# Attention scores for a head pair computed on two 64-row TensorE tiles, with PSUM pools re-divided and the scratch of related helpers moved

A Trainium2 kernel in Tile, reviewed for correctness before it was run.

## The reference

~~~python
import jax, jax.numpy as jnp
from jax import lax
import numpy as np
D_MODEL = 1024
BATCH = 1
SEQ = 2048
DEPTH = 2
CHUNK = 64
MIX_WIDTH = D_MODEL
ATT_HEADS = 8
ATT_HEAD_DIM = 64
ATT_WIDTH = ATT_HEADS * ATT_HEAD_DIM
LEFT_CHUNKS = 8
BAND = (LEFT_CHUNKS + 1) * CHUNK
REL_CLIP = 256
RET_HEADS = 4
RET_HEAD_DIM = 128
RET_WIDTH = RET_HEADS * RET_HEAD_DIM
SPLIT_WIDTHS = (ATT_WIDTH, ATT_WIDTH, ATT_WIDTH, ATT_WIDTH,
                RET_WIDTH, RET_WIDTH, RET_WIDTH, RET_WIDTH)
IN_WIDTH = sum(SPLIT_WIDTHS)
EPS = 1e-6
ROPE_BASE = 10000.0
NEG_INF = -1e30
kernel_name = "hybrid_chunked_attn_retention"
def rms_norm(x, gain=None):
    xf = x.astype(jnp.float32)
    y = xf * lax.rsqrt(jnp.mean(xf * xf, axis=-1, keepdims=True) + EPS)
    if gain is not None:
        y = y * gain.astype(jnp.float32)
    return y.astype(x.dtype)
def rotary_tables(positions, dim):
    inv_freq = 1.0 / (ROPE_BASE ** jnp.linspace(0.0, 1.0, dim // 2, dtype=jnp.float32))
    ang = positions.astype(jnp.float32)[:, None] * inv_freq[None, :]
    return jnp.cos(ang), jnp.sin(ang)
def apply_rotary(t, cos, sin):
    t1, t2 = jnp.split(t, 2, axis=-1)
    c = cos[None, :, None, :]
    s = sin[None, :, None, :]
    return jnp.concatenate([t1 * c - t2 * s, t1 * s + t2 * c], axis=-1)
def chunked_rel_attention(q, k, v, rel_bias):
    b, s, h, dh = q.shape
    nc = s // CHUNK
    qc = q.astype(jnp.float32).reshape(b, nc, CHUNK, h, dh)
    pad = ((0, 0), (LEFT_CHUNKS * CHUNK, 0), (0, 0), (0, 0))
    kp = jnp.pad(k.astype(jnp.float32), pad).reshape(b, nc + LEFT_CHUNKS, CHUNK, h, dh)
    vp = jnp.pad(v.astype(jnp.float32), pad).reshape(b, nc + LEFT_CHUNKS, CHUNK, h, dh)
    kb = jnp.concatenate([kp[:, j:j + nc] for j in range(LEFT_CHUNKS + 1)], axis=2)
    vb = jnp.concatenate([vp[:, j:j + nc] for j in range(LEFT_CHUNKS + 1)], axis=2)
    scores = jnp.einsum("bnqhd,bnkhd->bnhqk", qc, kb) * (dh ** -0.5)
    q_off = jnp.arange(CHUNK)[:, None] + LEFT_CHUNKS * CHUNK
    k_off = jnp.arange(BAND)[None, :]
    dist = q_off - k_off
    bias = rel_bias.astype(jnp.float32)[:, jnp.clip(dist, -REL_CLIP, REL_CLIP) + REL_CLIP]
    key_pos = (jnp.arange(nc)[:, None] - LEFT_CHUNKS) * CHUNK + k_off
    valid = (key_pos >= 0)[None, :, None, None, :]
    scores = jnp.where(valid, scores + bias[None, None], NEG_INF)
    p = jax.nn.softmax(scores, axis=-1)
    out = jnp.einsum("bnhqk,bnkhd->bnqhd", p, vb)
    return out.reshape(b, s, h * dh)
def chunkwise_retention(q, k, v, cos, sin):
    b, s, h, dk = q.shape
    dv = v.shape[-1]
    nc = s // CHUNK
    q = apply_rotary(q.astype(jnp.float32), cos, sin)
    k = apply_rotary(k.astype(jnp.float32), cos, sin) * (dk ** -0.5)
    v = v.astype(jnp.float32)
    log_g = jnp.log1p(-jnp.exp2(-5.0 - jnp.arange(h, dtype=jnp.float32)))
    idx = jnp.arange(CHUNK, dtype=jnp.float32)
    intra_decay = jnp.exp(jnp.abs(idx[:, None] - idx[None, :])[None] * log_g[:, None, None])
    k_decay = jnp.exp((CHUNK - 1 - idx)[None, :] * log_g[:, None])
    q_decay = jnp.exp((idx + 1.0)[None, :] * log_g[:, None])
    chunk_decay = jnp.exp(CHUNK * log_g)
    qc = q.reshape(b, nc, CHUNK, h, dk)
    kc = k.reshape(b, nc, CHUNK, h, dk)
    vc = v.reshape(b, nc, CHUNK, h, dv)
    att = jnp.einsum("bnihd,bnjhd->bnhij", qc, kc) * intra_decay[None, None]
    o_intra = jnp.einsum("bnhij,bnjhe->bnihe", att, vc)
    kv = jnp.einsum("bnjhd,hj,bnjhe->bnhde", kc, k_decay, vc)
    def step(state, kv_n):
        return state * chunk_decay[None, :, None, None] + kv_n, state
    _, states = lax.scan(step, jnp.zeros((b, h, dk, dv), jnp.float32), jnp.moveaxis(kv, 1, 0))
    states = jnp.moveaxis(states, 0, 1)
    o_inter = jnp.einsum("bnihd,hi,bnhde->bnihe", qc, q_decay, states)
    o = rms_norm(o_intra + o_inter)
    return o.reshape(b, s, h * dv)
def hybrid_layer(x, norm_gain, w_in, w_out, rel_bias, cos, sin):
    b, s, _ = x.shape
    hn = rms_norm(x, norm_gain)
    proj = hn @ w_in.astype(hn.dtype)
    cuts = list(np.cumsum(SPLIT_WIDTHS)[:-1])
    aq, ak, av, ag, rq, rk, rv, rg = jnp.split(proj, cuts, axis=-1)
    ya = chunked_rel_attention(aq.reshape(b, s, ATT_HEADS, ATT_HEAD_DIM),
                               ak.reshape(b, s, ATT_HEADS, ATT_HEAD_DIM),
                               av.reshape(b, s, ATT_HEADS, ATT_HEAD_DIM), rel_bias)
    yr = chunkwise_retention(rq.reshape(b, s, RET_HEADS, RET_HEAD_DIM),
                             rk.reshape(b, s, RET_HEADS, RET_HEAD_DIM),
                             rv.reshape(b, s, RET_HEADS, RET_HEAD_DIM), cos, sin)
    y = jnp.concatenate([ya * jax.nn.silu(ag.astype(jnp.float32)),
                         yr * jax.nn.silu(rg.astype(jnp.float32))], axis=-1).astype(x.dtype)
    return x + y @ w_out.astype(x.dtype)
def setup_inputs(seed: int = 0) -> dict:
    key = jax.random.key(seed)
    kx, kg, ki, ko, kb, kf = jax.random.split(key, 6)
    x = jax.random.normal(kx, (BATCH, SEQ, D_MODEL), jnp.float32)
    positions = jnp.arange(SEQ, dtype=jnp.int32)
    norm_gain = 1.0 + 0.02 * jax.random.normal(kg, (DEPTH, D_MODEL), jnp.float32)
    w_in = jax.random.normal(ki, (DEPTH, D_MODEL, IN_WIDTH), jnp.float32) * D_MODEL ** -0.5
    w_out = jax.random.normal(ko, (DEPTH, MIX_WIDTH, D_MODEL), jnp.float32) * MIX_WIDTH ** -0.5
    rel_bias = 0.1 * jax.random.normal(kb, (DEPTH, ATT_HEADS, 2 * REL_CLIP + 1), jnp.float32)
    final_gain = 1.0 + 0.02 * jax.random.normal(kf, (D_MODEL,), jnp.float32)
    return {"x": x, "positions": positions, "norm_gain": norm_gain, "w_in": w_in,
            "w_out": w_out, "rel_bias": rel_bias, "final_gain": final_gain}
def reference(x, positions, norm_gain, w_in, w_out, rel_bias, final_gain):
    cos, sin = rotary_tables(positions, RET_HEAD_DIM)
    for layer in range(DEPTH):
        x = hybrid_layer(x, norm_gain[layer], w_in[layer], w_out[layer], rel_bias[layer], cos, sin)
    return rms_norm(x, final_gain)
_drawn_inputs = setup_inputs
def setup_inputs(seed=0):
    import zlib
    import numpy as np
    out = dict(_drawn_inputs(seed))
    spreads = {}
    factors = {'rel_bias': 8.0, 'final_gain': 2.703}
    for name, (base, spread) in spreads.items():
        noise = np.random.default_rng([zlib.crc32(name.encode()), seed]).standard_normal(out[name].shape)
        drawn = base * np.exp(spread * noise) if base else spread * noise
        out[name] = __import__('jax').numpy.asarray(drawn.astype(out[name].dtype))
    for name, factor in factors.items():
        out[name] = (out[name] * factor).astype(out[name].dtype)
    return out
~~~

## The kernel before

This version passed the check below.

Parts that the change does not touch are left out, as marked.

~~~python
from contextlib import ExitStack
import concourse.bass as bass
import concourse.tile as tile
from concourse import mybir
from concourse.masks import make_identity
from concourse._compat import with_exitstack
F16 = mybir.dt.float16
BF16 = mybir.dt.bfloat16
F32 = mybir.dt.float32
I32 = mybir.dt.int32
AF = mybir.ActivationFunctionType
ALU = mybir.AluOpType
AX = mybir.AxisListType
PSUM = bass.MemoryType.PSUM
DRAM = bass.MemoryType.DRAM
P = 128
EPS = 1e-6
HALF_PI = 1.5707963267948966
RELW = 767
NEG = -1e20
LN_PSC = 10 * 0.6931471805599453
@with_exitstack
def hybrid_trunk(ctx: ExitStack, tc: tile.TileContext, x, pos, gain, gcol, w_in, w_out, rel, fgain,
                 invf, dmask, dcol, out):
    nc = tc.nc
    SEQ, D = x.shape
    DEPTH = w_in.shape[0]
    KT = D // P
    NT = SEQ // P
    NS = SEQ // 512
    NSW = 4
    act, dve, pool, pe, sp = nc.scalar, nc.vector, nc.gpsimd, nc.tensor, nc.sync
    E = mybir.EngineType
    ctx.enter_context(tc.manual_schedule(engines={E.PE, E.Activation, E.DVE, E.Pool}))
    cp = ctx.enter_context(tc.tile_pool(name="cp", bufs=1))
    b1 = ctx.enter_context(tc.tile_pool(name="b1", bufs=1))
    b2 = ctx.enter_context(tc.tile_pool(name="b2", bufs=2))
    b3 = ctx.enter_context(tc.tile_pool(name="b3", bufs=3))
    hp = ctx.enter_context(tc.tile_pool(name="hp", bufs=NS))
    w4 = ctx.enter_context(tc.tile_pool(name="w4", bufs=3))
    gp = ctx.enter_context(tc.tile_pool(name="gp", bufs=5))
    dp = ctx.enter_context(tc.tile_pool(name="dp", bufs=1, space=DRAM))
    psD = ctx.enter_context(tc.tile_pool(name="psD", bufs=2, space=PSUM))
    psS = ctx.enter_context(tc.tile_pool(name="psS", bufs=1, space=PSUM))
    psR = ctx.enter_context(tc.tile_pool(name="psR", bufs=4, space=PSUM))
    quarter = cp.tile([P, 1], F32, tag="warm", name="quarter")
    pool.memset(quarter, HALF_PI)
    rdc = cp.tile([P, 4], F32, tag="rdc", name="rdc")
    act.activation(rdc[:, 0:1], quarter, AF.Sin)
    ones = cp.tile([P, 1], BF16, tag="ones", name="ones")
    pool.memset(ones, 1.0)
    ident = cp.tile([P, P], F32, tag="ident", name="ident")
    make_identity(nc, ident)
    mhalf = cp.tile([P, 1], F32, tag="mhalf", name="mhalf")
    pool.memset(mhalf, -0.5)
    invf_sb = cp.tile([P, 1], F32, tag="invf", name="invf_sb")
    gsb = cp.tile([P, DEPTH * KT], F32, tag="gsb", name="gsb")
    dcs = cp.tile([P, 12], F32, tag="dcs", name="dcs")
    y_d = [dp.tile([P, D], F32, tag=f"y_d{t}", name=f"y_d{t}") for t in range(NT)]
    x_d = [dp.tile([P, D], F32, tag=f"x_d{t}", name=f"x_d{t}") for t in range(NT)]
    tab_d = [dp.tile([2, P, 512], F32, tag=f"tab{n}", name=f"tab{n}") for n in range(NS)]
    TWO_PI = 6.283185307179586
    P1 = TWO_PI * 4096.0
    PA, PB, PC, PD = 25600.0, 134.0, 1.921875, 84.0 / 16384.0
    PE_ = P1 - PA - PB - PC - PD
    QA = 6.28125
    QB = round((TWO_PI - QA) * 2.0 ** 21) / 2.0 ** 21
    QC = TWO_PI - QA - QB
    MAGIC = 12582912.0
    PI_CL = 3.14159250259399414
    def tables(ns, wk):
        ang, k, r, k2 = wk
        pi = k2.bitcast(I32)
        for i, n in enumerate(ns):
            src = pos[n * 512:(n + 1) * 512].rearrange("(h c) -> h c", h=2)[None].to_broadcast([64, 2, 256])
            sp.dma_start(pi[:, i * 256:(i + 1) * 256], src)
        yield
        def mulsub(dst, kk, c):
            dve.scalar_tensor_tensor(out=dst, in0=kk, scalar=-c, in1=dst, op0=ALU.mult, op1=ALU.add)
        def rnd(dst, src, mul):
            dve.tensor_scalar(dst, src, mul, MAGIC, op0=ALU.mult, op1=ALU.add)
            dve.tensor_scalar(dst, dst, -MAGIC, None, op0=ALU.add)
        act.activation(ang, pi, AF.Copy, scale=invf_sb[:, 0:1])
        yield
        rnd(k, ang, 1.0 / P1)
# ... lines 86 to 114 left out
    TAB_STEPS = 18
    class St:
        pass
    def norm_scale(sq, nm, ig=None, k=14):
        e = b2.tile([P, 1], I32, tag="p2e", name=f"e{nm}")
        s = b2.tile([P, 1], I32, tag="p2s", name=f"s{nm}", bufs=8)
        i = b2.tile([P, 1], I32, tag="p2i", name=f"i{nm}", bufs=12)
# ... lines 122 to 128 left out
    def gain_load(l):
        g = gains.setdefault(l, St())
        g.b = cp.tile([P, D], F32, tag="gb", name=f"gb{l}")
        sp.dma_start(g.b, gain[l:l + 1, :].to_broadcast([P, D]))
    def gain_scale(l):
        g = gains.setdefault(l, St())
        small = lambda tag, w=1, t=F32: b2.tile([P, w], t, tag=tag, name=f"{tag}{l}", bufs=1)
# ... lines 136 to 142 left out
        g.i = b2.tile([P, 1], F32, tag="gi", name=f"gi{l}")
# ... lines 144 to 155 left out
        g.m = b2.tile([P, 1], F32, tag="gm", name=f"gm{l}")
        g.e = b2.tile([P, 1], F32, tag="ge", name=f"ge{l}")
        g.s = b2.tile([P, 1], I32, tag="gv", name=f"gv{l}", bufs=1)
# ... lines 159 to 164 left out
    def mul_cols(tag, a, b, c, nm, bufs=3):
        t_ = b2.tile([P, 1], F32, tag=tag, name=f"{tag}{nm}", bufs=bufs)
# ... lines 167 to 172 left out
    def squares(xt, nm, junk):
        ss = b2.tile([P, 1], F32, tag="ss", name=f"ss{nm}", bufs=4)
        act.activation(junk, xt, AF.Square, accum_out=ss)
        return ss
    def rms_of(ss, m, e, nm):
        dve.tensor_scalar(ss, ss, m, e, op0=ALU.mult, op1=ALU.add)
        rs = b2.tile([P, 1], F32, tag="rs", name=f"rs{nm}", bufs=4)
        pool.tensor_tensor(rs, ss, mhalf, op=ALU.pow)
        return rs
    def hT_of(l, n):
        if (l, n) not in hT:
            hT[l, n] = (hp.tile([P, KT, 512], F16, tag="hTh", name=f"hTh{l}_{n}"),
                        hp.tile([P, KT, 512], F16, tag="hTl", name=f"hTl{l}_{n}"))
        return hT[l, n]
    def row_pair(nm):
        return (b2.tile([P, 1280], F16, tag="sc", name=f"rh{nm}")[:, 0:D],
                b2.tile([P, 1280], F16, tag="pq", name=f"rl{nm}")[:, 0:D])
    def rows_hi(rows, xt, s_=None):
        act.activation(rows[0], xt, AF.Copy, scale=1.0 if s_ is None else s_[:, 0:1])
    def rows_lo(rows, xt, s_=None):
        if s_ is None:
            dve.tensor_tensor(rows[1], xt, rows[0], op=ALU.subtract)
# ... lines 195 to 199 left out
    class Tok:
        def __init__(self, t, xt, rows):
            self.t, self.x, self.rows, self.nm = t, xt, rows, f"n0_{t}"
            self.hh, self.hl = (h_[:, :, t % 4 * P:(t % 4 + 1) * P] for h_ in hT_of(0, t // 4))
        def sq(self):
            self.ss = b2.tile([P, 1], F32, tag="ss", name=f"ss{self.nm}", bufs=4)
# ... lines 206 to 212 left out
        def tr(self):
            self.pt = []
            for h in range(2):
                pt = psR.tile([P, KT // 2, P], F32, tag="small", name=f"pt{self.nm}_{h}")
# ... lines 217 to 220 left out
        def hi(self):
            if self.rows:
                self.rw = (self.rows[:, 0:D], self.rows[:, D:2 * D])
                act.activation(self.rw[0], self.x, AF.Copy)
                return
            for h in range(2):
                act.activation(self.hh[:, h * KT // 2:(h + 1) * KT // 2, :], self.pt[h], AF.Copy,
                               scale=gains[0].s[:, 0:1])
        def lo(self):
            if self.rows:
                dve.tensor_tensor(self.rw[1], self.x, self.rw[0], op=ALU.subtract)
                return
            for h in range(2):
                ks = slice(h * KT // 2, (h + 1) * KT // 2)
                dve.scalar_tensor_tensor(out=self.hl[:, ks, :], in0=self.pt[h], scalar=gains[0].s[:, 0:1],
                                         in1=self.hh[:, ks, :], op0=ALU.mult, op1=ALU.subtract)
        def dma(self):
            transpose_rows(self.rw, self.hh, self.hl)
    TSEC = (0, 1, 4, 5)
    VSEC = (2, 6, 3, 7)
    def load_sec(src, nm, halves=False):
        v = src.rearrange("(k p) c -> p k c", p=P)
        if not halves:
            st = w4.tile([P, KT, P], F32, tag="w4", name=f"st{nm}")
            sp.dma_start(st, v)
            return [(st, 0, KT)]
        h = KT // 2
        st = [b2.tile([P, 3 - i, 512], F16, tag=("rot2", "rot3")[i], name=f"st{nm}_{i}") for i in range(2)]
        st = [t_[:, 0:2].rearrange("p a c -> p (a c)").bitcast(F32).rearrange("p (k c) -> p k c", c=P) for t_ in st]
        for i in range(2):
            sp.dma_start(st[i], v[:, i * h:(i + 1) * h, :])
        return [(st[i], i * h, (i + 1) * h) for i in range(2)]
    keep = lambda i: i
    def sumsq(sts, nm, dst):
        m1 = b2.tile([P, len(sts)], F32, tag="m1", name=f"m1{nm}", bufs=4)
        for i, (st, k0, k1) in enumerate(sts):
            act.activation(st if dst is None else dst[:, k0:k1, :], st, AF.Square, accum_out=m1[:, i:i + 1])
        if len(sts) == 2:
            dve.tensor_tensor(m1[:, 0:1], m1[:, 0:1], m1[:, 1:2], op=ALU.add)
        return m1[:, 0:1]
    def lowp(m1, nm):
        mb = b2.tile([P, 1], BF16, tag="mb", name=f"mb{nm}", bufs=4)
        dve.tensor_copy(mb, m1)
        return mb
    def allsum(mb, nm, lo=2.0 ** -60, ps=None):
        if ps is None:
            ps = psR.tile([P, 512], F32, tag="small", name=f"ms{nm}")
        pe.matmul(ps[:, 0:1], ones.to_broadcast([P, P]), mb, start=True, stop=True)
        m2 = b2.tile([P, 1], F32, tag="m2", name=f"m2{nm}")
        dve.tensor_scalar(m2, ps[:, 0:1], lo, None, op0=ALU.max)
        return m2
    def convert(sts, dh, dl, s_):
        for (st, k0, k1) in sts:
            act.activation(dh[:, k0:k1, :], st, AF.Copy, scale=s_[:, 0:1])
        yield
        for (st, k0, k1) in sts:
            dve.scalar_tensor_tensor(out=dl[:, k0:k1, :], in0=st, scalar=s_[:, 0:1], in1=dh[:, k0:k1, :],
                                     op0=ALU.mult, op1=ALU.subtract)
        yield
    class Grp:
        tdone = 0
        vdone = 0
    def T_units(g, iv, nm, j):
        if j == 1:
            g.c = mul_cols("c", iv[0], iv[1], 2.0 ** 9, nm)
            g.nc = mul_cols("nc", g.c, None, -1.0, nm)
            g.ci = b2.tile([P, 1], F32, tag="ci", name=f"ci{nm}", bufs=3)
            dve.reciprocal(g.ci, g.c)
        if j == 3:
            g.qk = mul_cols("qk", iv[2], iv[3], 1.0, nm)
            dve.tensor_scalar(g.msk, g.msk, g.rd, 2.0 ** (-7 - g.s), op0=ALU.mult, op1=ALU.mult)
    class Sections:
        def __init__(self, l, s, g, halves=False):
            g.msk = b2.tile([P, P], F32, tag="msk", name=f"msk{l}_{s}")
# ... lines 295 to 299 left out
            g.h = b3.tile([P, 4, KT, P], F16, tag="wh", name=f"wh{self.nm}")
            g.l = b3.tile([P, 4, KT, P], F16, tag="wl", name=f"wl{self.nm}")
        def load(self, j):
            o = TSEC[j] * 512 + self.s * P
            self.sts.append(load_sec(w_in[self.l, :, o:o + P], f"{self.nm}{j}", self.halves))
        def square(self, j):
            nm = f"{self.nm}{j}"
            self.sq[j] = lowp(sumsq(self.sts[j], nm, self.g.h[:, j]), nm)
        def scale(self, j):
            nm = f"{self.nm}{j}"
            self.sv[j], self.iv[j] = norm_scale(allsum(self.sq[j], nm), nm, gains[self.l].i)
        def split(self, j):
# ... lines 312 to 314 left out
            T_units(g, iv, nm, j)
    def prep_T(l, s, g, halves=False, w=None):
        w = w or Sections(l, s, g, halves)
        w.load(0)
# ... lines 319 to 344 left out
    def prep_V(l, s, g):
        nm = f"V{l}_{s}"
        g.vh = b3.tile([P, KT, 512], F16, tag="wh", name=f"wh{nm}")
        g.vl = b3.tile([P, KT, 512], F16, tag="wl", name=f"wl{nm}")
# ... lines 349 to 355 left out
        def cv(j, s_):
            return convert(sts[j], g.vh[:, :, j * P:(j + 1) * P], g.vl[:, :, j * P:(j + 1) * P], s_)
        def rest(k):
            for _ in range(k):
                yield
# ... lines 361 to 389 left out
    def prep_V_next(l, g):
# ... lines 391 to 394 left out
        for j in (2, 3):
            st = b2.tile([P, KT, P], F32, tag="q", name=f"st{nm}{j}")
# ... lines 397 to 399 left out
        g.vh = b3.tile([P, KT, 512], F16, tag="wh", name=f"wh{nm}")
        g.vl = b3.tile([P, KT, 512], F16, tag="wl", name=f"wl{nm}")
# ... lines 402 to 416 left out
    def prep_Omax(l, go):
        nm = f"O{l}"
        mm = b2.tile([P, KT], F32, tag="omax", name=f"omax{nm}")
# ... lines 420 to 431 left out
        m1 = b2.tile([P, 1], F32, tag="m1", name=f"m1{nm}", bufs=4)
# ... lines 433 to 438 left out
        go.os = b2.tile([P, 1], F32, tag="o_s", name=f"o_s{l}")
        go.oi = b2.tile([P, 1], F32, tag="o_i", name=f"o_i{l}")
# ... lines 441 to 443 left out
    def prep_O(l, c, g, go):
        nm = f"O{l}_{c}"
        g.vh = b3.tile([P, KT, 512], F16, tag="wh", name=f"wh{nm}")
        g.vl = b3.tile([P, KT, 512], F16, tag="wl", name=f"wl{nm}")
# ... lines 448 to 455 left out
    NH = 4 * 2 * DEPTH
    rel_d = dp.tile([NH, RELW + 1], F32, tag="rel_d", name="rel_d")
    def rel_reverse():
        c8 = (RELW + 1) // P
        rl = b2.tile([P, D], F32, tag="q", name="rl")
        rt = b1.tile([P, c8, NH], F32, tag="dT", name="rt")
        anti = b1.tile([P, KT, P], F16, tag="ktok", name="anti").rearrange("p k c -> p (k c)").bitcast(F32)[:, 0:P]
# ... lines 463 to 468 left out
        ps = psR.tile([P, c8, NH], F32, tag="small", name="rlt")
# ... lines 470 to 473 left out
        for hf in range(2):
            pr = psR.tile([P, c8 // 2, P], F32, tag="small", name=f"rlr{hf}")
# ... lines 476 to 481 left out
    def bias_scratch(l, s):
        for hh in range(2):
            h = 2 * s + hh
            d = dp.tile([P * RELW], F32, tag=f"toep{h % 4}", name=f"toep{l}_{h}")
# ... lines 486 to 491 left out
    def bias_tiles(l, s, g):
        g.bias = []
        for hh in range(2):
            h = 2 * s + hh
            bt = b3.tile([P, 640], F32, tag="bias", name=f"bias{l}_{h}")
# ... lines 497 to 501 left out
            pool.memset(bt[0:64, 576:640], NEG)
            act.activation(bt, bt, AF.Copy, scale=g.ci[:, 0:1])
            g.bias.append(bt)
            yield
    pipe = []
    def in_turn(i):
        if not ring.get("free"):
            return
        tc.keep_in_program_order(i)
    def flow(k=0):
        if len(pipe) > k:
            pipe.pop(0)()
    deferred = []
    def later(k, fn):
        deferred.append([k, fn])
    def tick():
        due = []
        for d in deferred:
            d[0] -= 1
            if d[0] <= 0:
                due.append(d)
        for d in due:
            deferred.remove(d)
            d[1]()
    def in_order(apart, terms):
        return [(kt, w) for w in terms for kt in range(KT)] if apart else [(kt, w) for kt in range(KT) for w in terms]
    def dense_T(l, s, n, g, st):
        hh, hl = hT[l, n]
        nm = f"{l}_{s}_{n}"
        st.tabc = b1.tile([P, 512], F32, tag="tabc", name=f"tabc{nm}")
        st.tabs = b1.tile([P, 512], F32, tag="tabs", name=f"tabs{nm}")
        def tab_load():
            while n not in tab_done:
                assert bg
                pull(1)
            in_turn(sp.dma_start(st.tabc, tab_d[n][0]))
            in_turn(sp.dma_start(st.tabs, tab_d[n][1]))
        first = (l, s, n) == (0, 0, 0)
        def soon(fn):
            if first:
                fn()
            else:
                later(1, fn)
        def evacuate(j, ps):
            if j == 0:
                st.q = b2.tile([P, 2, 2, 512], F16, tag="q", name=f"q{nm}")
                qq = b1.tile([P, 2, 512], F16, tag="qq", name=f"qq{nm}")
                act.activation(qq[:, 0, :], ps, AF.Copy, scale=2.0 ** -16)
                def q_rest():
                    dve.scalar_tensor_tensor(out=qq[:, 1, :], in0=ps, scalar=2.0 ** -16, in1=qq[:, 0, :], op0=ALU.mult,
                                             op1=ALU.subtract)
                    soon(q_copies)
                def q_copies():
                    for hx in range(2):
                        for half in range(2):
                            in_turn(sp.dma_start(st.q[half * 64:half * 64 + 64, hx], qq[hx * 64:hx * 64 + 64]))
                soon(q_rest)
            elif j == 1:
                st.k = b3.tile([P, 2, 512], F16, tag="k", name=f"k{nm}")
                kk = b1.tile([P, 2, 512], F16, tag="swp", name=f"kk{nm}")
                kh, kl = kk[:, 0, :], kk[:, 1, :]
                act.activation(kh, ps, AF.Copy, scale=2.0 ** -16)
                def k_rest():
                    dve.scalar_tensor_tensor(out=kl, in0=ps, scalar=2.0 ** -16, in1=kh, op0=ALU.mult, op1=ALU.subtract)
                    sp.dma_start(st.k[0:64, 0, :], kh[0:64, :])
                    sp.dma_start(st.k[64:128, 1, :], kh[64:128, :])
                    sp.dma_start(st.k[64:128, 0, :], kl[0:64, :])
                    sp.dma_start(st.k[0:64, 1, :], kl[64:128, :])
                soon(k_rest)
            else:
                w = 5 - j
                rot = b2.tile([P, w, 512], F16, tag=f"rot{j}", name=f"rot{nm}_{j}")
                if j == 2:
                    raw = rot[:, 1:3].rearrange("p a c -> p (a c)").bitcast(F32)
                else:
                    raw = b1.tile([P, 512], F32, tag="qq", name=f"raw{nm}")
                act.activation(raw, ps, AF.Copy, scale=2.0 ** -16)
                def swap(rot=rot, raw=raw, j=j):
                    swp = b1.tile([P, 512], F32, tag="swp", name=f"swp{nm}_{j}")
                    sp.dma_start(swp[0:64, :], raw[64:128, :])
                    sp.dma_start(swp[64:128, :], raw[0:64, :])
                    def turn():
                        pool.tensor_tensor(raw, raw, st.tabc, op=ALU.mult)
                        pool.tensor_tensor(swp, swp, st.tabs, op=ALU.mult)
                        pool.tensor_tensor(raw, raw, swp, op=ALU.add)
                    def upper():
                        act.activation(rot[:, 0], raw, AF.Copy)
                    def lower():
                        dve.tensor_tensor(rot[:, 1], raw, rot[:, 0], op=ALU.subtract)
                    def third():
                        act.activation(rot[:, 2], rot[:, 0], AF.Copy, scale=2.0 ** -11)
                    def tokens():
                        st.kt = b1.tile([P, KT, P], F16, tag="ktok", name=f"kt{nm}")
                        sp.dma_start_transpose(out=st.kt, in_=rot.rearrange("p a c -> p (a c)"))
                    if not first:
                        plan = {3: turn, 6: upper, 7: lower, **({9: third} if j == 2 else {10: tokens})}
                    elif j == 2:
                        plan = {4: turn, 11: upper, 12: lower, 13: third}
                    else:
                        plan = {3: turn, 5: upper, 6: lower, 7: tokens}
                    for k_, fn in plan.items():
                        later(k_, fn)
                if j == 2:
                    st.rq = rot
# ... lines 606 to 611 left out
        if first:
            ps = [psD.tile([P, 512], F32, tag="dense", name=f"dT{nm}_{j}") for j in range(2)]
            for (j, a) in ((0, 0), (0, 1), (0, 2), (1, 0), (1, 1), (1, 2), (0, 3), (1, 3)):
                cs = slice(a * P, (a + 1) * P)
                m = 0
                for (w_, h_) in ((g.h, hh), (g.h, hl), (g.l, hh)):
# ... lines 618 to 624 left out
        for j in range(2 if first else 0, 4):
            if j == 2 and not first:
                tab_load()
            if first:
                ps = psR.tile([P, 512], F32, tag="small", name=f"dT{nm}_{j}")
            else:
                ps = psD.tile([P, 512], F32, tag="dense", name=f"dT{nm}_{j}")
# ... lines 632 to 635 left out
            for kt, (w_, h_) in in_order(j == 0, ((g.h, hh), (g.l, hh), (g.h, hl))):
                pe.matmul(ps, w_[:, j, kt, :], h_[:, kt, :], start=(m == 0), stop=(m == 23))
                m += 1
                if m in (8, 16) or (m == 24 and first):
                    yield
            evacuate(j, ps)
            yield
    def dense_V(l, s, n, g, st):
        hh, hl = hT[l, n]
        nm = f"{l}_{s}_{n}"
        st.v = b3.tile([P, 4, 2, 129], F16, tag="v", name=f"v{nm}")
# ... lines 647 to 651 left out
        for a in range(4):
            ps = psD.tile([P, 512], F32, tag="dense", name=f"dV{nm}_{a}")
            m = 0
            for kt, (w_, h_) in in_order(a == 0, ((g.vh, hh), (g.vh, hl), (g.vl, hh))):
                pe.matmul(ps, h_[:, kt, a * P:(a + 1) * P], w_[:, kt, :], start=(m == 0), stop=(m == 23))
                m += 1
                if m in (8, 16):
                    yield
            rv = gp.tile([P, 3, P], F16, tag="rv", name=f"rv{nm}_{a}")
            gt = gp.tile([P, 256], F32, tag="gt", name=f"gt{nm}_{a}")
            pv_ = ps[:, 0:P].rearrange("p (h d) -> p h d", h=2)
            vh_ = st.v[:, a, :, 0:64]
            act.activation(vh_, pv_, AF.Copy, scale=2.0 ** -16)
            act.activation(gt, ps[:, 256:512], AF.Tanh, scale=g.ugh[:, 0:1])
            act.activation(rv[:, 0], ps[:, P:256], AF.Copy, scale=g.urv[:, 0:1])
            act.activation(rv[:, 2], rv[:, 0], AF.Copy, scale=2.0 ** -11)
            def rests(a=a, ps=ps, pv_=pv_, vh_=vh_, rv=rv, gt=gt):
                dve.scalar_tensor_tensor(out=st.v[:, a, :, 65:129], in0=pv_, scalar=2.0 ** -16, in1=vh_,
                                         op0=ALU.mult, op1=ALU.subtract)
                dve.scalar_tensor_tensor(out=rv[:, 1], in0=ps[:, P:256], scalar=g.urv[:, 0:1], in1=rv[:, 0],
                                         op0=ALU.mult, op1=ALU.subtract)
                dve.scalar_tensor_tensor(out=gt, in0=gt, scalar=1.0, in1=ps[:, 256:512], op0=ALU.add, op1=ALU.mult)
            later(1, rests)
            st.rv.append(rv)
            st.g.append(gt)
            yield
    def attention(l, s, n, g, st, prev):
        units = []
        for a in range(4):
            for hx in range(2):
                units.append((a, hx))
        ya = {}
        def qk(a, hx):
            u = St()
            u.a, u.hx = a, hx
            u.nm = f"{l}_{s}_{n}_{a}_{hx}"
            u.nb = nb = min(5, 4 * n + a + 1)
            u.w = w = nb * P
            u.kts = [(st if t // 4 == n else prev, t % 4) for t in range(4 * n + a + 1 - nb, 4 * n + a + 1)]
            S = psS.tile([P, 1024], F32, tag="S", name=f"S{u.nm}")
            cs = slice(a * P, (a + 1) * P)
            cuts = sorted({0, nb} | {j for j in range(nb) if u.kts[j] == (st, 0) or j == 4})
            for j0, j1 in zip(cuts, cuts[1:]):
                q_, a_ = u.kts[j0]
                k_ = q_.k[:, hx, a_ * P:(a_ + j1 - j0) * P]
                o = S[:, j0 * P:j1 * P]
                pe.matmul(o, st.q[:, hx, 0, cs], k_, start=True, stop=False)
                pe.matmul(o, st.q[:, hx, 1, cs], k_, start=False, stop=True)
            v = b2.tile([P, 640], F32, tag="sc", name=f"sc{u.nm}")[:, 0:w]
            m = b2.tile([P, 1], F32, tag="mq", name=f"mq{u.nm}")
            dve.tensor_tensor_reduce(out=v, in0=S[:, 0:w], in1=g.bias[hx][:, 640 - w:640], scale=1.0, scalar=-3.0e38,
                                     op0=ALU.add, op1=ALU.max, accum_out=m)
            dve.tensor_scalar(m, m, g.nc[:, 0:1], LN_PSC, op0=ALU.mult, op1=ALU.add)
            act.activation(v, v, AF.Exp, bias=m[:, 0:1], scale=g.c[:, 0:1])
            pq = b2.tile([P, 1280], F16, tag="pq", name=f"pq{u.nm}")
            act.activation(pq[:, 0:w], v, AF.Copy)
            pool.tensor_tensor(pq[:, w:2 * w], v, pq[:, 0:w], op=ALU.subtract)
            u.p = b2.tile([P, 10, P], F16, tag="pT", name=f"pT{u.nm}")[:, 0:2 * nb, :]
            later(1, lambda: sp.dma_start_transpose(out=u.p, in_=pq[:, 0:2 * w]))
            return u
        def pv(u):
            t = 4 * n + u.a
            if u.hx == 0:
                ya[u.a] = psR.tile([P, 2, 256], F32, tag="small", name=f"o{u.nm}")
            o = ya[u.a]
            for b, (q_, a_) in enumerate(u.kts):
                v_ = q_.v[:, a_, u.hx, :]
                pe.matmul(o[:, u.hx, 0:129], u.p[:, b, :], v_, start=(b == 0), stop=False)
                pe.matmul(o[:, u.hx, 0:65], u.p[:, u.nb + b, :], v_[:, 0:65], start=False, stop=(b == u.nb - 1))
            if u.hx == 0:
                return
            y = b2.tile([P, 2, 64], F32, tag="ya", name=f"ya{u.nm}")
            rl = b2.tile([P, 2, 1], F32, tag="rl", name=f"rl{u.nm}")
            def out_():
# ... lines 726 to 732 left out
                yf = y.rearrange("p h d -> p (h d)")
                later(1, lambda: in_turn(sp.dma_start(y_d[t][:, s * P:(s + 1) * P], yf)))
            later(1, out_)
        ret = retention(l, s, n, g, st)
        rounds_ret = (5, 10, 10, 14, 14, 18, 18, 23) if (l, s, n) == (0, 0, 0) else [6 * a + b for a in range(4) for b in (0, 5)]
        for i, (a, hx) in enumerate(units):
            flow(1)
            u = qk(a, hx)
            for r in range(3 * i, 3 * i + 3):
                for _ in range(rounds_ret.count(r)):
                    next(ret, None)
                if r % 3 == 2:
                    pipe.append(lambda u=u: pv(u))
                yield
    def products(out_, pairs):
        for i, (w_, m_) in enumerate(pairs):
            pe.matmul(out_, w_, m_, start=(i == 0), stop=(i + 1 == len(pairs)))
    def upper_of(dst, src):
        act.activation(dst[:, 0], src, AF.Copy, scale=2.0 ** -11)
    def rest_of(dst, src):
        dve.scalar_tensor_tensor(out=dst[:, 1], in0=dst[:, 0], scalar=-2.0 ** 11, in1=src, op0=ALU.mult, op1=ALU.add)
    def retention(l, s, n, g, st):
        for a in range(4):
# ... lines 756 to 759 left out
            r1 = psR.tile([P, 512], F32, tag="small", name=f"r1{nm}")
            products(r1[:, 0:P], [(st.rk[:, i, cs], st.rq[:, j, cs]) for i, j in ((0, 0), (0, 1), (1, 0))])
            dT = b1.tile([P, 2, P], F16, tag="dT", name=f"dT{nm}")
# ... lines 763 to 766 left out
            r2 = psR.tile([P, 512], F32, tag="small", name=f"r2{nm}")
# ... lines 768 to 773 left out
            if not last:
                kh, kl = st.kt[:, a, :], st.kt[:, 4 + a, :]
                products(r2[:, P:2 * P], [(kh, rv[:, 0]), (kh, rv[:, 1]), (kl, rv[:, 0])])
                if t == 0:
                    ring["state"] = b1.tile([P, P], F32, tag="state", name=f"state{nm}")
                ns = ring["state"]
                sh = ring["halves"] = b1.tile([P, 2, P], F16, tag="sh", name=f"sh{nm}")
# ... lines 781 to 790 left out
            ss = b2.tile([P, 1], F32, tag="rss", name=f"rss{nm}")
            def fin(t=t, a=a, r2=r2, ss=ss, nm=nm):
                y = b1.tile([P, P], F32, tag="yr", name=f"yr{nm}")
# ... lines 794 to 800 left out
            later(1, lambda r2=r2, ss=ss: act.activation(r2[:, 2 * P:3 * P], r2[:, 0:P], AF.Square,
                                                         accum_out=ss))
            later(2, root)
            yield
    def y_load(l, t):
# ... lines 806 to 808 left out
        if t < 8:
            u.y = w4.tile([P, D], F32, tag="w4", name=f"yy{u.nm}")
        else:
            u.y = b2.tile([P, D], F32, tag="q", name=f"yy{u.nm}")
        i = sp.dma_start(u.y, y_d[t])
        if t > 1:
            in_turn(i)
        return u
    def x_load(l, u):
        if l + 1 == DEPTH or u.t < 12:
            f = (hT[l, 0] if l + 1 == DEPTH else hT_of(l + 1, NS - 1))[u.t // 2 % 2].rearrange("p k c -> p (k c)").bitcast(F32)
            u.x = f[:, u.t % 2 * D:(u.t % 2 + 1) * D]
        else:
            u.x = w4.tile([P, D], F32, tag="w4", name=f"xx{u.nm}")
        i = sp.dma_start(u.x, x[u.t * P:(u.t + 1) * P, :] if l == 0 else x_d[u.t])
        if u.t:
            in_turn(i)
    def y_squares(l, u):
        u.m = b2.tile([P, 1], F32, tag="ym", name=f"ym{u.nm}")
        if l + 1 == DEPTH or u.t < 8:
            f = (hT[l, 1] if l + 1 == DEPTH else hT_of(l + 1, NS - 2))[u.t // 2 % 2].rearrange("p k c -> p (k c)")
            u.rows = [f[:, (u.t % 2 * 2 + i) * D:(u.t % 2 * 2 + i + 1) * D] for i in range(2)]
        else:
            u.rows = row_pair(u.nm)
        act.activation(u.rows[0], u.y, AF.Square, accum_out=u.m)
    def y_scale(u, go):
        dve.tensor_scalar(u.m, u.m, 2.0 ** -100, None, op0=ALU.max)
        u.sy, iy = norm_scale(u.m, u.nm)
        u.sc = b2.tile([P, 1], F32, tag="osc", name=f"osc{u.nm}", bufs=4)
        dve.tensor_scalar(u.sc, iy, go.oi[:, 0:1], None, op0=ALU.mult)
    def y_turn(u):
        if u.t + 1 == NT:
            u.h, u.lo = (b2.tile([P, 10, P], F16, tag="pT", name=f"y{c}{u.nm}")[:, 0:KT, :] for c in "hl")
        else:
            u.h = b1.tile([P, KT, P], F16, tag=("tabc", "qq")[u.t % 2], name=f"yh{u.nm}")
            u.lo = b1.tile([P, KT, P], F16, tag=("tabs", "swp")[u.t % 2], name=f"yl{u.nm}")
        transpose_rows(u.rows, u.h, u.lo)
    def final(t, xt, at):
        def sq():
            return squares(xt, f"f{t}", psS.tile([P, D], F32, tag="S", name=f"fj{t}"))
        def mul(rs):
            keep(dve.scalar_tensor_tensor(out=xt, in0=xt, scalar=rs[:, 0:1], in1=ring["fg"], op0=ALU.mult, op1=ALU.mult))
            sp.dma_start(out[t * P:(t + 1) * P, :], xt)
        r = []
        at(2, lambda: r.append(sq()))
        at(3, lambda: r.append(rms_of(r[0], 1.0 / D, EPS, f"f{t}")))
        at(5, lambda: mul(r[1]))
    def residual(l, t, xt, at, rows, on_pe):
        hh, hl = (h_[:, :, t % 4 * P:(t % 4 + 1) * P] for h_ in hT_of(l, t // 4))
        nm = f"n{l}_{t}"
        u = St()
        def sq():
            u.ss = squares(xt.rearrange("p (k c) -> p k c", c=P), nm, hh)
        def root():
            u.rs = rms_of(u.ss, gains[l].m, gains[l].e, nm)
        def mul():
            u.x = xt if on_pe or rows else psS.tile([P, D], F32, tag="S", name=f"xn{nm}")
            dve.scalar_tensor_tensor(out=u.x, in0=xt, scalar=u.rs[:, 0:1], in1=gains[l].b, op0=ALU.mult, op1=ALU.mult)
        def turn():
            u.p = psS.tile([P, KT, P], F32, tag="S", name=f"pt{nm}")
            for kt in range(KT):
                pe.transpose(u.p[:, kt, :], xt[:, kt * P:(kt + 1) * P], ident)
        def upper():
            if on_pe:
                act.activation(hh, u.p, AF.Copy)
            else:
                u.rows = rows or row_pair(nm)
                rows_hi(u.rows, u.x)
        def lower():
            if on_pe:
                dve.tensor_tensor(hl, u.p, hh, op=ALU.subtract)
            else:
                rows_lo(u.rows, u.x)
        at(2, sq)
        at(3, root)
        if on_pe:
            at(5, mul)
            at(7, turn)
            at(8, upper)
            at(9, lower)
        else:
            at(4, mul)
            at(5, upper)
            at(6, lower)
            at(7, lambda: transpose_rows(u.rows, hh, hl))
    def final_half(t, xt, c):
        lo, hi = xt[:, 0:512], xt[:, 512:1024]
        junk = psS.tile([P, D], F32, tag="S", name=f"fj{t}_{c}")
        ss = b2.tile([P, 1], F32, tag="ss", name=f"ssf{t}_{c}", bufs=4)
# ... lines 898 to 908 left out
        rs = b2.tile([P, 1], F32, tag="rs", name=f"rsf{t}", bufs=4)
# ... lines 910 to 932 left out
    def wout(l, go, gc, us, wT=None):
# ... lines 934 to 938 left out
        for r in range(6 * NT):
# ... lines 940 to 965 left out
            if r // 3 == 2 * NT - 1 and end:
                for m in range(16 * (i % 3), 16 * (i % 3) + 16):
# ... lines 968 to 971 left out
                    if m % 24 == 0:
                        ps = psD.tile([P, 512], F32, tag="dense", name=f"dO{l}_{t}_{c}_{q}")
# ... lines 974 to 981 left out
            if i % 3 == 0:
                ps = psD.tile([P, 512], F32, tag="dense", name=f"dO{l}_{t}_{c}")
# ... lines 984 to 1041 left out
    def norm_steps(ts, spaces, rows):
        def load(u, k):
            u.x = spaces[k] if spaces else w4.tile([P, D], F32, tag="w4", name=f"xin{u.t}")
# ... lines 1045 to 1065 left out
    def weight_steps():
# ... lines 1067 to 1073 left out
        def v_init():
            g.vh = b3.tile([P, KT, 512], F16, tag="wh", name=f"wh{nm}")
            g.vl = b3.tile([P, KT, 512], F16, tag="wl", name=f"wl{nm}")
# ... lines 1077 to 1104 left out
    xa = b3.tile([P, 2, D], F32, tag="wh", name="xa")
    xb = b3.tile([P, 2, D], F32, tag="wl", name="xb")
# ... lines 1107 to 1117 left out
    class Scales:
        used = 0
        def __init__(self, nm, w):
            self.nm, self.w = nm, w
            self.m = b2.tile([P, 2], F32, tag="qm", name=f"m1{nm}", bufs=5)[:, 0:w]
        def sq(self, k, src, dst):
            act.activation(dst, src, AF.Square, accum_out=self.m[:, k:k + 1])
        def lp(self):
            self.mb = b2.tile([P, 2], BF16, tag="qb", name=f"mb{self.nm}")[:, 0:self.w]
            dve.tensor_copy(self.mb, self.m)
        def sc(self):
# ... lines 1129 to 1132 left out
            if w == 2 and nm == "V2":
                ps_, w = b2.tile([P, 1], F32, tag="m2", name=f"m2s{nm}"), 1
                dve.tensor_reduce(ps_, ps, axis=AX.X, op=ALU.add)
                ps = ps_
            m2, e, s_, i_ = (b2.tile([P, 2], (F32, I32, I32, I32)[i], tag=f"q{i}", name=f"sc{i}{nm}",
# ... lines 1138 to 1150 left out
    W = Sections(0, 0, g00, False)
# ... lines 1152 to 1156 left out
    t0 = tables((0,), [gp.tile([P, 256], F32, tag="gt", name=f"wk{i}") for i in range(4)])
# ... lines 1158 to 1174 left out
    ms0 = psS.tile([P, D], F32, tag="S", name="ms0")
# ... lines 1176 to 1178 left out
    g00.vh = b3.tile([P, KT, 512], F16, tag="wh", name="whV0_0")
    g00.vl = b3.tile([P, KT, 512], F16, tag="wl", name="wlV0_0")
# ... lines 1181 to 1248 left out
    for l in range(DEPTH):
        gO = [Grp(), Grp()]
        go = Grp()
        for s in range(NSW):
            g = grp(l, s)
            for n in range(NS):
# ... lines 1255 to 1266 left out
                if (l, s) == (0, 0) and 0 < n < NS - 1:
                    pairs = [xs0[0], w4.tile([P, D], F32, tag="w4", name="rows8") if n == 1 else xs0[1]]
# ... lines 1269 to 1309 left out
        if l + 1 == DEPTH:
            ring["fg"] = b3.tile([P, D], F32, tag="wh", name="fg")
# ... lines 1312 to 1365 left out
def kernel(**inputs):
# ... lines 1367 to 1373 left out
    for name, a in arrays_of(inputs).items():
        arrays[f"in_{name}_dram"] = a
        args.append(nc.dram_tensor(f"in_{name}_dram", a.shape, _mybir.dt.from_np(a.dtype), kind="ExternalInput").ap())
    shape = arrays["in_x_dram"].shape
    args.append(nc.dram_tensor("out_0_dram", shape, _mybir.dt.from_np(_np.dtype("float32")), kind="ExternalOutput").ap())
# ... lines 1379 to 1383 left out
~~~

## The change

The change drops the SBUF-to-SBUF copies that duplicated and restacked q and k. It keeps each head's fp16 high and low halves on the 64 partitions where the projection leaves them. Both heads of a query tile are then scored together as two 64-row matmul streams that can overlap, using three products (hi·hi, lo·hi, hi·lo) and an order that keeps the streams in different PSUM banks. The score tile grows to three banks, so `psR` drops to three, `allsum` borrows a dense bank, and the final norm's junk output moves to an idle `hT` tile.

~~~diff
--- before.py
+++ after.py
@@ -41,9 +41,9 @@
     gp = ctx.enter_context(tc.tile_pool(name="gp", bufs=5))
     dp = ctx.enter_context(tc.tile_pool(name="dp", bufs=1, space=DRAM))
     psD = ctx.enter_context(tc.tile_pool(name="psD", bufs=2, space=PSUM))
     psS = ctx.enter_context(tc.tile_pool(name="psS", bufs=1, space=PSUM))
-    psR = ctx.enter_context(tc.tile_pool(name="psR", bufs=4, space=PSUM))
+    psR = ctx.enter_context(tc.tile_pool(name="psR", bufs=3, space=PSUM))
     quarter = cp.tile([P, 1], F32, tag="warm", name="quarter")
     pool.memset(quarter, HALF_PI)
     rdc = cp.tile([P, 4], F32, tag="rdc", name="rdc")
     act.activation(rdc[:, 0:1], quarter, AF.Sin)
@@ -263,9 +263,9 @@
         dve.tensor_copy(mb, m1)
         return mb
     def allsum(mb, nm, lo=2.0 ** -60, ps=None):
         if ps is None:
-            ps = psR.tile([P, 512], F32, tag="small", name=f"ms{nm}")
+            ps = psD.tile([P, 512], F32, tag="dense", name=f"ms{nm}")
         pe.matmul(ps[:, 0:1], ones.to_broadcast([P, P]), mb, start=True, stop=True)
         m2 = b2.tile([P, 1], F32, tag="m2", name=f"m2{nm}")
         dve.tensor_scalar(m2, ps[:, 0:1], lo, None, op0=ALU.max)
         return m2
@@ -542,33 +542,19 @@
                 fn()
             else:
                 later(1, fn)
         def evacuate(j, ps):
-            if j == 0:
-                st.q = b2.tile([P, 2, 2, 512], F16, tag="q", name=f"q{nm}")
-                qq = b1.tile([P, 2, 512], F16, tag="qq", name=f"qq{nm}")
-                act.activation(qq[:, 0, :], ps, AF.Copy, scale=2.0 ** -16)
-                def q_rest():
-                    dve.scalar_tensor_tensor(out=qq[:, 1, :], in0=ps, scalar=2.0 ** -16, in1=qq[:, 0, :], op0=ALU.mult,
-                                             op1=ALU.subtract)
-                    soon(q_copies)
-                def q_copies():
-                    for hx in range(2):
-                        for half in range(2):
-                            in_turn(sp.dma_start(st.q[half * 64:half * 64 + 64, hx], qq[hx * 64:hx * 64 + 64]))
-                soon(q_rest)
-            elif j == 1:
-                st.k = b3.tile([P, 2, 512], F16, tag="k", name=f"k{nm}")
-                kk = b1.tile([P, 2, 512], F16, tag="swp", name=f"kk{nm}")
-                kh, kl = kk[:, 0, :], kk[:, 1, :]
-                act.activation(kh, ps, AF.Copy, scale=2.0 ** -16)
-                def k_rest():
-                    dve.scalar_tensor_tensor(out=kl, in0=ps, scalar=2.0 ** -16, in1=kh, op0=ALU.mult, op1=ALU.subtract)
-                    sp.dma_start(st.k[0:64, 0, :], kh[0:64, :])
-                    sp.dma_start(st.k[64:128, 1, :], kh[64:128, :])
-                    sp.dma_start(st.k[64:128, 0, :], kl[0:64, :])
-                    sp.dma_start(st.k[0:64, 1, :], kl[64:128, :])
-                soon(k_rest)
+            if j < 2:
+                both = (b2, b3)[j].tile([P, 2, 512], F16, tag="qk"[j], name=f"{'qk'[j]}{nm}")
+                act.activation(both[:, 0, :], ps, AF.Copy, scale=2.0 ** -16)
+                def rest():
+                    dve.scalar_tensor_tensor(out=both[:, 1, :], in0=ps, scalar=2.0 ** -16, in1=both[:, 0, :],
+                                             op0=ALU.mult, op1=ALU.subtract)
+                soon(rest)
+                if j == 0:
+                    st.q = both
+                else:
+                    st.k = both
             else:
                 w = 5 - j
                 rot = b2.tile([P, w, 512], F16, tag=f"rot{j}", name=f"rot{nm}_{j}")
                 if j == 2:
@@ -679,29 +665,60 @@
         units = []
         for a in range(4):
             for hx in range(2):
                 units.append((a, hx))
-        ya = {}
+        ya, pairs = {}, {}
+        def scores(a):
+            nb = min(5, 4 * n + a + 1)
+            w = nb * P
+            nm = f"{l}_{s}_{n}_{a}"
+            kts = [(st if t // 4 == n else prev, t % 4) for t in range(4 * n + a + 1 - nb, 4 * n + a + 1)]
+            S = psS.tile([P, 1536], F32, tag="S", name=f"S{nm}")
+            cs = slice(a * P, (a + 1) * P)
+            todo = []
+            for hx in range(2):
+                rows = slice(hx * 64, hx * 64 + 64)
+                c = hx * 640
+                cuts = sorted({0, nb, *(j for j in range(nb) if kts[j] == (st, 0) or (c + j * P) % 512 == 0)})
+                banks = {}
+                for j0, j1 in zip(cuts, cuts[1:]):
+                    banks.setdefault((c + j0 * P) // 512, []).append((j0, j1))
+                order = {1: (0, 1, 2), 2: ((0, 3, 4), (1, 2, 5))}[len(banks)]
+                if len(banks) == 1:
+                    order = (order,)
+                elif hx == 0:
+                    order = ((0, 4, 5), (1, 2, 3))
+                else:
+                    order = ((0, 4, 5), (1, 2, 3))
+                steps_ = sorted((o, b, i) for b, os in zip(banks, order) for i, o in enumerate(os))
+                at = 0
+                for _, b, i in steps_:
+                    for j0, j1 in banks[b]:
+                        todo.append((at, 1 - hx, len(todo), rows, c, b, i, j0, j1))
+                        at += j1 - j0
+            opened, left = set(), {}
+            for x in todo:
+                left[x[5], x[3].start] = left.get((x[5], x[3].start), 0) + 1
+            for _, _, _, rows, c, b, i, j0, j1 in sorted(todo, key=lambda x: x[0:3]):
+                q_, a_ = kts[j0]
+                left[b, rows.start] -= 1
+                pe.matmul(S[:, c + j0 * P:c + j1 * P], st.q[rows, (0, 1, 0)[i], cs],
+                          q_.k[rows, (0, 0, 1)[i], a_ * P:(a_ + j1 - j0) * P], start=b not in opened,
+                          stop=left[b, rows.start] == 0)
+                opened.add(b)
+            return S, nb, w, kts
         def qk(a, hx):
             u = St()
             u.a, u.hx = a, hx
             u.nm = f"{l}_{s}_{n}_{a}_{hx}"
-            u.nb = nb = min(5, 4 * n + a + 1)
-            u.w = w = nb * P
-            u.kts = [(st if t // 4 == n else prev, t % 4) for t in range(4 * n + a + 1 - nb, 4 * n + a + 1)]
-            S = psS.tile([P, 1024], F32, tag="S", name=f"S{u.nm}")
-            cs = slice(a * P, (a + 1) * P)
-            cuts = sorted({0, nb} | {j for j in range(nb) if u.kts[j] == (st, 0) or j == 4})
-            for j0, j1 in zip(cuts, cuts[1:]):
-                q_, a_ = u.kts[j0]
-                k_ = q_.k[:, hx, a_ * P:(a_ + j1 - j0) * P]
-                o = S[:, j0 * P:j1 * P]
-                pe.matmul(o, st.q[:, hx, 0, cs], k_, start=True, stop=False)
-                pe.matmul(o, st.q[:, hx, 1, cs], k_, start=False, stop=True)
+            if hx == 0:
+                pairs[a] = scores(a)
+            S, u.nb, u.w, u.kts = pairs[a]
+            nb, w = u.nb, u.w
             v = b2.tile([P, 640], F32, tag="sc", name=f"sc{u.nm}")[:, 0:w]
             m = b2.tile([P, 1], F32, tag="mq", name=f"mq{u.nm}")
-            dve.tensor_tensor_reduce(out=v, in0=S[:, 0:w], in1=g.bias[hx][:, 640 - w:640], scale=1.0, scalar=-3.0e38,
-                                     op0=ALU.add, op1=ALU.max, accum_out=m)
+            dve.tensor_tensor_reduce(out=v, in0=S[:, hx * 640:hx * 640 + w], in1=g.bias[hx][:, 640 - w:640], scale=1.0,
+                                     scalar=-3.0e38, op0=ALU.add, op1=ALU.max, accum_out=m)
             dve.tensor_scalar(m, m, g.nc[:, 0:1], LN_PSC, op0=ALU.mult, op1=ALU.add)
             act.activation(v, v, AF.Exp, bias=m[:, 0:1], scale=g.c[:, 0:1])
             pq = b2.tile([P, 1280], F16, tag="pq", name=f"pq{u.nm}")
             act.activation(pq[:, 0:w], v, AF.Copy)
@@ -844,9 +861,9 @@
             u.lo = b1.tile([P, KT, P], F16, tag=("tabs", "swp")[u.t % 2], name=f"yl{u.nm}")
         transpose_rows(u.rows, u.h, u.lo)
     def final(t, xt, at):
         def sq():
-            return squares(xt, f"f{t}", psS.tile([P, D], F32, tag="S", name=f"fj{t}"))
+            return squares(xt.rearrange("p (k c) -> p k c", c=P), f"f{t}", hT[DEPTH - 1, 2][0][:, :, 0:P])
         def mul(rs):
             keep(dve.scalar_tensor_tensor(out=xt, in0=xt, scalar=rs[:, 0:1], in1=ring["fg"], op0=ALU.mult, op1=ALU.mult))
             sp.dma_start(out[t * P:(t + 1) * P, :], xt)
         r = []
~~~

## The check

The check is the build for the chip, then a run in the instruction-level simulator with its race detector on. The run must end, and the outputs must be finite and agree with the reference within bounds. The ways it can end:

A. it passes
B. a data race: two accesses to the same memory (SBUF, PSUM or DRAM) that nothing orders, a PSUM bank conflict among them
C. a semaphore race: a wait that different increments can meet, or an increment or clear that is not ordered with a wait and can change what the wait sees
D. deadlock or hang: instructions wait on each other for ever, whether the build finds the cycle, the simulator stops, or the run times out
E. NaN or inf turns up in an output or on the way
F. wrong values: finite, but they differ from the reference by more than the check allows
G. a read of memory that was never written or still holds another tile's data, or an access out of bounds
H. the build refuses the kernel: no space, an operand or instruction that the hardware rules do not allow, or a check of the builder such as low-precision accumulation
I. the chip stops the program with an error

## The review, before the run

**PSUM budget.** `psD` has 2 banks, `psS` has one [P,1536] F32 slot of 3 banks, and `psR` has 3. The total is 8. Head 0 uses columns 0–639 and head 1 uses 640–1279, inside 1536. No piece exceeds 512 columns or crosses a bank, because `cuts` includes every `(c + j * P) % 512 == 0`.

**Row tiles in one bank.** Bank 1 is shared by head 0 (512–639) and head 1 (640–1023). The Trainium skill's PSUM page says two row tiles must not write one bank at the same time.
- For nb=5, in 128-column units, head 0 uses b0 at 0–4, b1 at 4–7 and b0 at 7–15.
- Head 1 uses b1 at 0–3, b2 at 3–9 and b1 at 9–15.
- In issue order, a head-1 b2 matmul precedes head 0's first b1 matmul. A head-0 b0 matmul precedes head 1's return to b1.
- In-order start plus sequential use of each row tile therefore keeps them apart without relying on exact timing. The extra cuts at a=0..3 preserve this.
- For nb≤3 the heads use banks 0 and 1. For nb=4 head 0 stays in bank 0.

**Written bits.** `start=b not in opened` starts each bank once. In bank 1 head 1 goes first. Head 0's later `start=False` finds clear bits and overwrites, and terms i=1,2 add. All four quadrants are written (M=128). Per-piece `stop` is incomplete.

**Values.** `(0, 1, 0)[i]` with `(0, 0, 1)[i]` gives hi·hi, lo·hi and hi·lo. Only lo·lo is lost, about 2^-22 relative. Both operands start at partition 0 or 64. Key runs are cut at `(st, 0)`, so none spans `prev` and `st`.

**S lifetime.** S now lives from `qk(a,0)` to head 1's reduce three rounds later.
- Another "S" tile first written in that span could close a cycle through DVE order.
- The remaining users are `ms0` (prologue), `residual` (`xn`, `pt`) and `final_half`.
- `final` squared early in the output phase and has been moved off S.
- `residual` uses S only on the PE path or without `rows`. Likely S is used only after the last attention. The call is not visible.

**DVE reads of S.** Both reduces are traced after all score matmuls, so the tile dependencies on banks 0–2 order them.

**psR with three slots.** In steady state at round 6(a+1) the live tiles are `r2(a)`, `o(a)` and `r1(a+1)`, exactly three. `r2(a+1)` comes five rounds later, when those have been read. The first trip's rounds (10,10), (14,14), (18,18) also peak at three if `fin` comes within four ticks. Prologue `Tok.tr` takes two per token, so two tokens no longer fit at once. PE would wait, and that is a cycle only if a DVE or ACT reader sits behind later PE work.

**allsum in psD.** The dense remainder is deferred by one tick, which falls before the next dense tile. At most one dense tile plus the sum is live, and `m2` reads the sum at once. The exception is the first `dense_T`, which holds both banks over many yields. An `allsum` without `ps` there would deadlock. The prologue seems to use `Scales` with `ms0` instead. A dense readout deferred by two ticks in `wout` would be the other danger.

**q, k.** `b2` tag "q" and `b3` tag "k" keep their 2 and 3 slots. The tiles are now first written by ACT rather than DMA. The previous q is fully read before its slot returns. `rest` is traced long before attention reads q or k.

**final.** The output `hT[DEPTH - 1, 2][0][:, :, 0:P]` is F16 [P,8,128] and matches the rearranged input. `residual` already squares into such a view with an fp32 accumulator. Visible last-layer storage uses `hT[l,0]` and `hT[l,1]`, so index 2 looks idle.

**Least trusted place:** PSUM slot order, meaning `allsum` against the first `dense_T`, and S or `psR` held across rounds.

A 0.63, B 0.08, C 0.01, D 0.14, E 0.02, F 0.04, G 0.03, H 0.04, I 0.01

Forecast: A.

## The result

The version failed with a data race.

~~~text
PsumBankConflict: PSUM bank conflict (core 0): PE WRITE(S0_0_1_0_1599) and the earlier PE WRITE(S0_0_1_0_1599) both use PSUM bank 3, partitions 0-31, and nothing orders them: the earlier instruction is PE instruction #1340 and engine PE is only synchronized with PE instructions through #1228. PSUM collision: two Tensor Engine matmuls from different row tiles (stationary operands at SBUF partitions 64 and 0, tiling mode 64x128) write the same PSUM bank quadrant (partitions 0-127 and 0-127) without ordering. The PE array runs different row tiles of one tiling mode concurrently; on trn2 this is NRT error 1004 (PSUM_COLLISION) at 4 or more fp32 columns per matmul and silently wrong sums at 1-2 columns. Order the two with a semaphore wait, or put them on different banks. (neuron-cc's scheduler fences such pairs, in a pass concourse does not run; Tile serializes the accesses to each PSUM bank.)
Prior Instruction I-1600 :  PE Matmult out=[dt.float32@S0_0_1_0_1599_set+640:[[1536, 128], [1, 384]]] in=[dt.float16@k0_0_0_644_set+65536:[[1024, 64], [1, 384]], dt.float16@q0_0_1_1019_set+65536:[[1024, 64], [1, 128]]] start_tensor_calc=True stop_tensor_calc=False tile_size=(64, 128) tile_position=(64, 0) ldweights=False 
Current Instruction I-1604 :  PE Matmult out=[dt.float32@S0_0_1_0_1599_set+512:[[1536, 128], [1, 128]]] in=[dt.float16@k0_0_1_1071_set:[[1024, 64], [1, 128]], dt.float16@q0_0_1_1019_set:[[1024, 64], [1, 128]]] start_tensor_calc=False stop_tensor_calc=False tile_size=(64, 128) tile_position=(0, 0) ldweights=False 
~~~

## Why

**The fault.** The new `scores` lets two row tiles of the PE array write one PSUM bank, and only the order of issue separates them. `rows = slice(hx * 64, hx * 64 + 64)` places head 0's operands at partitions 0–63 and head 1's at 64–127, which gives row tiles 0 and 64. `c = hx * 640` starts head 1 at column 640. The second bank of S holds columns 512–1023, so head 0's fifth key block (512–639) and head 1's first three (640–1023) share it.

**The trip.** The tile S0_0_1_0 is l=0, s=0, n=1, a=0. There `nb = min(5, 4 * n + a + 1)` is 5. In the n=0 trips nb is 1 to 4, head 0 ends at column 512 or earlier, and the heads share no bank. This is the first score tile in which they do.

Head 0 is cut at 0, 4, 5 and head 1 at 0, 3, 4, 5. The sort on (`at`, `1 - hx`, position) issues:

| at | head | bank of S | columns |
|---|---|---|---|
| 0 | 1 | 1 | 640–1023, start |
| 0 | 0 | 0 | 0–511, start |
| 3 | 1 | 2 | 1024–1151, start |
| 4 | 1 | 2 | 1152–1279 |
| 4 | 0 | 1 | 512–639, no start |

The first and fifth entries are the two instructions in the message. I-1600 writes +640 for 384 columns with start true at tile position (64, 0). I-1604 writes +512 for 128 columns with start false at (0, 0). The numbers differ by four, as the table requires. The message calls the bank 3, which fits S lying directly after the two `psD` banks.

**What orders them.** Nothing that the checker accepts. `scores` contains no wait; its only means is `sorted(todo, key=lambda x: x[0:3])`. The tool reports PE as synchronized with PE only through #1228, while the earlier write is #1340. Issue order on one queue does not count, because row tiles run concurrently.

The same gap occurs a second time in each full-band tile. Head 0's last bank-1 product is at 6, and head 1 returns to bank 1 at 9. There are 12 such tiles per (l, s) and 96 over the kernel. The run stopped at the first.

**Why the earlier kernel was clean.** The q copies repeated each head's values on both 64-partition halves and the k copies stacked its high and low halves over all 128 partitions, so a score matmul used the whole array height. Each head also had its own S tile. There were no two row tiles to collide.

**What is unrelated.** `psR` with `bufs=3`, `allsum` in `psD` and the new junk view in `final` do not touch this pair. The `evacuate` rewrite matters only because it leaves the heads on separate halves.

**Repair.** None is shown. One candidate is a wait on a completion semaphore at both crossings: head 1's last hi·hi piece in bank 1 before head 0's first bank-1 piece, and head 0's last bank-1 piece before head 1's next one (not run). This would supply real order and probably cost some of the overlap.

Another candidate is separate banks. Five blocks need two banks per head, so S would take four. With `psD` at 2, `psR` would fall to 2 (not run), against a steady-state count of three live tiles in the review. Three banks cannot keep the heads in separate banks, because two heads needing two banks each must share one. Issuing all of head 0 and then all of head 1 would leave bank 1 shared and unordered.

**Not settled.** The message says Tile serializes accesses to each PSUM bank, yet no order was present here. The evidence does not say why, nor whether `manual_schedule` plays a part. The run shows nothing about values or conflicts past this point.

## On a chip

Two row tiles of one mode writing one bank and quadrant at once raise error 1004 on trn2, or give silently wrong sums at 1–2 columns (the Trainium skill, "PSUM — Partial Sum Buffer"). Whether these two overlap on a chip is not shown: two head-1 matmuls on I-1600's own row tile are issued between them, and the skill's "TensorE: Matmul & The Clock Gate" has matmuls start and end in program order, so timing may keep them apart. No wait guarantees it.

## The review in hindsight

The review found the shared bank, stated the rule against it and worked out the right positions: head 1 in bank 1 at 0–3, head 0 at 4–7, head 1 again at 9–15. It then closed the suspicion with "In-order start plus sequential use of each row tile therefore keeps them apart without relying on exact timing."

That step took order of issue for synchronization. An in-order start says when a matmul begins. It does not say that an earlier matmul on another row tile has finished writing its bank. Sequential use of a row tile does not say it either, since the drain of one matmul overlaps the fill of the next. The rule it relied on leaves synchronization between row tiles to software, so the question was which wait orders the two writes.

The printed code names no such wait. `scores` issues every matmul in one loop whose order comes from `sorted(todo, key=lambda x: x[0:3])`, and it contains no explicit wait or dependency, so any order had to come from Tile, which the review did not examine for this pair. A second check was available: the `at` counter models streamed columns, so the scheme rests on a timing plan.

B received 0.08, and the least-trusted place was put at PSUM slot order. The run reached the simulator and met the bank conflict first.

## What to carry to other kernels

When a change splits matmuls onto row tiles (operands at partition 0 and at 64), list for every trip which PSUM banks each row tile writes. Any bank quadrant written by both in one tiling mode needs a wait or an explicit drain at each handover, or separate banks; a careful issue order on the PE queue is not accepted as ordering. Count the largest trip first: here the short bands shared nothing, and the conflict appeared at the first band of five blocks. An output wider than one bank per head needs whole banks per head if it is to avoid sharing.
